# A change to a kernel

A Trainium2 kernel in raw Bass. Each change is traced through the code before it is run; then its result is given, and at the end why.

## The inputs

From the reference program:

~~~python
D_MODEL = 1024
BATCH = 1
SEQ = 256
DEPTH = 2
HEAD_DIM = 64
N_HEADS = D_MODEL // HEAD_DIM
ATTN_WIDTH = N_HEADS * HEAD_DIM
ATTN_SCALE = HEAD_DIM ** -0.5
N_MIXERS = 4
Q_BLOCK = 128
ROW_CHUNK = 128
REL_BUCKETS = 32
REL_MAX_DIST = 2048
DILATED_PAIRS = ((128, 1), (512, 4), (2048, 16))
SB_CLIP = 60.0
NSA_KV_HEADS = 4
NSA_GROUP = N_HEADS // NSA_KV_HEADS
NSA_KV_WIDTH = NSA_KV_HEADS * HEAD_DIM
NSA_CMP_LEN = 32
NSA_CMP_STRIDE = 16
NSA_CMP_HIDDEN = 256
NSA_SEL_BLOCK = 64
NSA_TOP_N = 16
NSA_WINDOW = 512
MOBA_BLOCK = 256
MOBA_TOP_K = 3
N_EXPERTS = 16
N_GROUPS = 4
EXPERTS_PER_GROUP = N_EXPERTS // N_GROUPS
MOE_TOP_K = 2
D_EXPERT = 256
MOE_BLOCK = 256
DEEPNORM_ALPHA = (2 * DEPTH) ** 0.25
DEEPNORM_BETA = (8 * DEPTH) ** -0.25
LN_EPS = 1e-5
NEG_INF = -1e30
FORCED_SCORE = 1e9
GROUP_HEADS = 4
GROUP_WIDTH = D_MODEL // N_GROUPS
HEAD_DIM_2 = GROUP_WIDTH // GROUP_HEADS
MIX_WIDTH = N_GROUPS * GROUP_WIDTH
CONV_WIDTH = 3
RWKV_DECAY_RANK = 64
RET_CHUNK = 128
def setup_inputs(seed=0):
    out = dict(first_inputs(seed))
    for name, value in second_inputs(seed + 1).items():
        if name != "x":
            out[name + "_2"] = value
    return out
def setup_inputs(seed=0):
    import zlib
    import numpy as np
    out = dict(_drawn_inputs(seed))
    spreads = {}
    factors = {'ffn1_norm_2': 3.624,
     'rwkv_w2_f_2': 8.0,
     'rwkv_w2_b_2': 8.0,
     'rwkv_a0_f_2': 4.785,
     'rwkv_a0_b_2': 4.973,
     'rwkv_a2_f_2': 4.368,
     'rwkv_a2_b_2': 4.38,
     'rwkv_k_k_2': 21.942,
     'rwkv_k_a_2': 5.891,
     'rwkv_lnx_g_2': 8.0,
     'rwkv_lnx_b_2': 30.454,
     'ret_gn_g_2': 7.527,
     'mla_q_a_norm_2': 8.0,
     'mla_kv_a_norm_2': 8.0,
     'ffn2_norm_2': 5.382,
     'final_norm_2': 8.29}
    for name, (base, spread) in spreads.items():
        noise = np.random.default_rng([zlib.crc32(name.encode()), seed]).standard_normal(out[name].shape)
        drawn = base * np.exp(spread * noise) if base else spread * noise
        out[name] = jnp.asarray(drawn.astype(out[name].dtype))
    for name, factor in factors.items():
        out[name] = (out[name] * factor).astype(out[name].dtype)
    return out
~~~

## The kernel

This version passes the check below. Parts that the changes do not touch are left out, as marked.

~~~python
from contextlib import ExitStack
import concourse.bass as bass
import numpy as np
from concourse import mybir
F32 = mybir.dt.float32
F32R = mybir.dt.float32r
I32 = mybir.dt.int32
U32 = mybir.dt.uint32
ALU = mybir.AluOpType
ACT = mybir.ActivationFunctionType
AX_X = mybir.AxisListType.X
P = 128
SEQ = 256
TILES = SEQ // P
D = 1024
KC = D // P
HD = 64
HEADS = 16
PAIRS = HEADS // 2
GROUPS = 3
# ... lines 21 to 26 left out
EUNIT = 2 * D
# ... lines 28 to 31 left out
SLOTS = 4
NEG = -1e30
SB_CLIP = 60.0
CH = 64
MIX_HEADS = 4
U_CHUNKS = 30
(U_CX, U_CB, U_CC, U_RQ, U_RK, U_RV, U_RG, U_QA, U_CKV, U_KR, U_R, U_K, U_V, U_WD, U_AD, U_GD) = (
    0, 2, 4, 6, 8, 10, 12, 14, 17, 18, 19, 21, 23, 25, 26, 27)
# ... lines 40 to 51 left out
def constants():
# ... lines 53 to 65 left out
    same = (r // HD) == (c // HD)
    out["ones_head"] = same * 1.0
    out["ones"] = np.ones((P, SEQ))
    out["sb_mask"] = (c > P - 1 - r) * 1.0
# ... lines 70 to 81 stand in the diff
    out["keep"] = np.tile(np.concatenate([t % CH != 0, t % CH != CH - 1])[None] * 1.0, (P, 1))
    inv_r = 10000.0 ** (-(np.arange(32, dtype=np.float32)) / np.float32(32))
    inv_m = 10000.0 ** (-(np.arange(16, dtype=np.float32)) / np.float32(16))
    out["inv"] = np.stack([np.tile(inv_r.astype(np.float32), 4), np.tile(inv_m.astype(np.float32), 8)], 1)
    out["eps"] = np.tile(np.array([[1e-5, 1e-6, 64e-5, 1.0, 0.0]]), (P, 1))
    dist = 255 - np.arange(3 * P)
# ... lines 88 to 94 left out
    half = lambda m: np.ascontiguousarray((m * 0x3F80).astype(np.uint16)).view(np.float32)
# ... lines 96 to 102 left out
    out["before"] = np.tile(lower4.reshape(1, 16), (P, 1))
# ... lines 104 to 107 left out
K_IOTA, K_SEL, K_ROW, K_TRI, K_ONE, K_GRP, N_PLACE = 0, 640, 656, 661, 725, 789, 795
def layout(inputs):
    f = {k: np.asarray(v) for k, v in inputs.items()}
    def rows(w):
# ... lines 112 to 190 left out
def build_kernel(nc, d, out):
    ctx = ExitStack()
    consts = constants()
    with ctx:
        def sb(name, shape, dt=F32):
            return ctx.enter_context(nc.sbuf_tensor(name, shape, dt))
        def sem(name):
            return ctx.enter_context(nc.semaphore(name))
        base = nc.sbuf_base + -nc.sbuf_base % 32
        def place(name, at, shape, dt=F32):
            return nc.alloc_sbuf_tensor_at(name, shape, dt, offset=base + 4 * at)
        n_tab = sum(consts[k].shape[1] for k in CONST_ORDER)
        plan, at = {}, 0
# ... lines 204 to 226 left out
        psum = ctx.enter_context(nc.psum_tensor("psum", [P, 8, 512], F32))
        rel_dram = nc.dram_tensor("rel_dram", [HEADS, GROUPS * 3 * P], F32, kind="Internal").ap()
        at, T = 0, {}
# ... lines 230 to 233 left out
        def carve(at, *shape):
            size = int(np.prod(shape))
            v = scratch[:, at:at + size]
            names = "abcd"[:len(shape)]
            if len(shape) == 1:
                return v
            return v.rearrange(f"p ({' '.join(names)}) -> p {' '.join(names)}",
                               **{n: s for n, s in zip(names[1:], shape[1:])})
# ... lines 242 to 323 left out
        def load_units(sp, units, n, floats, first_waits=None):
            r = sync_ring
            turns = n // SLOTS
            first = r.next
            lanes = [(first + k) % SLOTS for k in range(SLOTS)]
            def load(k, s, value, src):
                if not isinstance(value, int) or value > 0:
                    sp.wait_ge(ring_free[s], value)
                sp.dma_start(ring[:, s, 0:floats], src).then_inc(ring_full[s], 16)
# ... lines 333 to 339 left out
            if turns - start > 1:
                with sp.Fori(0, turns - start) as i:
                    for k, s in enumerate(lanes):
                        src = units[bass.ds(i * SLOTS + (start * SLOTS + k), 1)].rearrange("o p n -> (o p) n")
# ... lines 344 to 351 left out
        DIL_V = GROUPS
        def load_dilated(sp):
            for u in (0, DIL_V, 1, 2):
                src = d["dil_v"][0] if u == DIL_V else d["dil_qk"][0, u]
                sp.dma_start(ring[:, u, 0:unit_floats(u)], src).then_inc(ring_full[u], 16)
# ... lines 357 to 383 left out
        def act_split(j, i=0, floats=UNIT):
            s = (act_ring.next + j) % SLOTS
            nc.scalar.wait_ge(ring_full[s], i * 16 + 16 * (act_ring.count[s] + j // SLOTS + 1))
            nc.scalar.copy(ring_hi[:, s, 0:floats], ring[:, s, 0:floats]).then_inc(high_ready, 1)
# ... lines 388 to 400 left out
        def dve_add():
            nc.vector.wait_ge(acc_ready, dve_u.acc + 1)
            dve_u.acc += 1
            for t in range(TILES):
                nc.vector.tensor_tensor(x[:, t, :], x[:, t, :], acc[:, t, :], ALU.add).then_inc(acc_used, 1)
        def dve_norm(update, ln=False, rms=False, gain=None, turn=True, flip=False):
# ... lines 407 to 503 left out
        def pe_turn(rows, flip=False, counted=True, warm=0):
# ... lines 505 to 521 left out
                                last = nc.tensor.transpose(dst, src, T["ident"])
# ... lines 523 to 544 left out
        def pe_project_some(slots, units, first=True, last_units=True, ready=None, value=0):
# ... lines 546 to 561 left out
        def end_project(bank=0):
# ... lines 563 to 623 left out
        def act_glu(chunks, more=True):
# ... lines 625 to 643 left out
        def dve_glu(chunks, more=True):
# ... lines 645 to 854 left out
                v.tensor_scalar(diag[:, t, :], T["ident"], slot[:, t:t + 1], None, ALU.mult)
# ... lines 856 to 1116 left out
            def body(p, par, more):
                qk = lambda g: more and project_qk(p + 1, g)
                vv = lambda t: more and project_v(p + 1, t)
                scores(p, 0, par); scores(p, 1, par); qk(0)
                turn_probs(p, 0, par); scores(p, 2, par); vv(0)
                weigh(p, 0, par); turn_probs(p, 1, par); vv(1)
                scores(p, 3, par); weigh(p, 1, par); turn_probs(p, 2, par); qk(1)
                weigh(p, 2, par); turn_probs(p, 3, par); qk(2); weigh(p, 3, par)
# ... lines 1125 to 1187 left out
            def body(p, par, more, more2):
                vv = lambda t: more and take_v(p + 1, t, 1 - par)
                biased_max(p, 0, par); biased_max(p, 1, par)
                normalise(p, 0, par); normalise(p, 1, par); more and split(p + 1, 1)
                biased_max(p, 2, par); vv(0); normalise(p, 2, par); vv(1)
                biased_max(p, 3, par); normalise(p, 3, par); more and split(p + 1, 2)
                if more2:
                    split(p + 2, 0)
                    split(p + 2, DIL_V)
                if not more:
                    dve_split(0, floats=2 * D)
                    dve_output(0)
                v.wait_ge(o_ready, p + 1)
                dst = oT[:, bass.ds(p, 1), :].rearrange("p o (t n) -> p (o t) n", t=TILES)
                v.tensor_copy(dst, psum[:, 7, 0:SEQ].rearrange("p (t n) -> p t n", t=TILES)[:, :, ::-1])\
                 .then_inc(o_copied, 1)
# ... lines 1204 to 1226 left out
        def act_dilated():
            act = nc.scalar
            def take_qk(p, g, par):
# ... lines 1230 to 1232 left out
                act.copy(qk_sb[:, par, g, SEQ:2 * SEQ], psum[:, 0, SEQ:2 * SEQ]).then_inc(qk_copied, 1)
# ... lines 1234 to 1238 left out
            def take_probs(p, u, par):
                a, t = divmod(u, 2)
                act.wait_ge(probsT_ready, 4 * p + u + 1)
                src = psum[:, 5:7, :].rearrange("p b c -> p (b c)")[:, 0:GROUPS * width(t)]
                act.copy(probsT[:, a, unit_cols(t)], src).then_inc(probsT_copied, 1)
            def split(p, u):
                n = unit_floats(u)
                act.wait_ge(ring_full[u], 16 * p + 16)
                act.copy(unit_hi(u), ring[:, u, 0:n]).then_inc(high_ready, 1)
            def body(p, par, more, more2):
                qk = lambda g: more and take_qk(p + 1, g, 1 - par)
                exps(p, 0, par); exps(p, 1, par); more and split(p + 1, 1); qk(0)
                take_probs(p, 0, par); exps(p, 2, par); take_probs(p, 1, par); more and split(p + 1, 2)
                exps(p, 3, par); take_probs(p, 2, par); more2 and split(p + 2, 0); qk(1)
                more2 and split(p + 2, DIL_V)
                if not more:
                    act_split(0, floats=2 * D)
                    act_output(0, v_copied, TILES * PAIRS)
                take_probs(p, 3, par)
                qk(2)
# ... lines 1259 to 1274 left out
        def pool_rows(n, rows=2):
# ... lines 1276 to 1279 left out
        def pool_bias():
            pool = nc.gpsimd
            pool.wait_ge(rel_stored, 16)
            def load(p, par):
                for a in range(2):
                    src = bass.AP(tensor=rel_dram.tensor, offset=p * (2 * GROUPS * 3 * P) + a * GROUPS * 3 * P,
# ... lines 1286 to 1294 left out
        def pe_sticks():
# ... lines 1296 to 1310 left out
            def project_v(p):
# ... lines 1312 to 1314 left out
                for t in range(TILES):
                    for k in range(KC):
                        tok, cols = slice(t * P, (t + 1) * P), slice(k * 384 + 2 * P, k * 384 + 3 * P)
# ... lines 1318 to 1321 left out
            def scores(p, a):
# ... lines 1323 to 1328 left out
                first = pe.matmul(psum[:, 2 + a, 0:P], q[:, 0:P], k[:, P:SEQ], start=True, stop=True)
                if a == 0:
                    first.then_inc(ring_free[slots[p % SLOTS][0]], 1)
# ... lines 1332 to 1422 left out
        def act_sticks():
            act = nc.scalar
            def take_qk(p, par):
                act.wait_ge(qk_ready, GROUPS * PAIRS + p + 1)
                act.copy(sb_qk[:, par, :], psum[:, 0, :]).then_inc(qk_copied, 1)
# ... lines 1428 to 1449 left out
            for p in range(PAIRS):
                if p + 1 < PAIRS:
                    logs(p + 1)
                for a in range(2):
                    act.wait_ge(probsT_ready, 4 * PAIRS + p * 2 + (a + 1))
                    act.copy(sb_aT[:, a, :], psum[:, 4 + a, 0:3 * P]).then_inc(probsT_copied, 1)
# ... lines 1456 to 1465 left out
        uT = carve(0, 28, SEQ)
        rope = carve(20736, 4, SEQ)
        B0 = 28 * SEQ
# ... lines 1469 to 1476 left out
        M0 = B0 + 7680
# ... lines 1478 to 1480 left out
        ml_t = carve(B0 + 2560, MIX_HEADS, SEQ)
        ml_kr = carve(B0, 2, SEQ)
        ml_v = carve(M0 + 3584, TILES, SEQ)
# ... lines 1484 to 1498 stand in the diff
        rw_S = rowf[:, 1024:1536].rearrange("p (d n) -> p d n", d=4)
        rw_G = rowf[:, 1536:2048].rearrange("p (d n) -> p d n", d=4)
        rw_ks = uT[:, 16:18, :]
        rw_U = uT[:, U_WD:U_WD + 2, :].rearrange("p c n -> p (c n)").rearrange("p (d n) -> p d n", d=4)
        rw_Sc = carve(18 * SEQ, 4, HD)
        rw_PC = place("rw_PC", plan["PC"], [P, 4, 4])[:]
        rw_om = place("rw_om", plan["om"], [P, 2])[:]
        pr_lw, pr_a = carve(B0, 4, SEQ), carve(B0 + 1024, 4, SEQ)
        pr_L, pr_E1 = carve(B0 + 2048, 4, SEQ), carve(B0 + 3072, 4, SEQ)
# ... lines 1508 to 1523 left out
        rw_mats, rw_masked, rw_N, rw_T0 = sem("rw_mats"), sem("rw_masked"), sem("rw_N"), sem("rw_T0")
        rw_Yr, rw_Yc, rw_ZT, rw_Tn = sem("rw_Yr"), sem("rw_Yc"), sem("rw_ZT"), sem("rw_Tn")
        rw_BKr, rw_BKc = sem("rw_BKr"), sem("rw_BKc")
        rw_Gr, rw_Gc_v, rw_Gc_a = sem("rw_Gr"), sem("rw_Gc_v"), sem("rw_Gc_a")
# ... lines 1528 to 1534 stand in the diff
            return buf.unsqueeze(1)
        def col(l, c, n=1):
            return vec[:, l, c:c + n]
# ... lines 1538 to 1569 left out
        def pe_inputs(l):
            pe = nc.tensor
            def body(i, units, first, slots):
                for u in range(units):
                    s, turn = slots[u]
                    pe.wait_ge(low_ready, 4 * i + (base + first // 3 + u + 1))
                    for c in range(3):
                        m = 3 * u + c
                        if first + m >= 28:
                            continue
                        if m >= 4:
                            pe.wait_ge((u_copied_v, u_copied_a)[m % 2], 6 * i + 14 * l + (first + m - 4) // 2 + 1)
                        for k in range(KC):
                            cols = slice(k * 384 + c * P, k * 384 + (c + 1) * P)
                            last = products(psum[:, m % 4, 0:SEQ], ring_hi[:, s, cols], ring_lo[:, s, cols],
                                            xT_hi[:, k, :], xT_lo[:, k, :], start=(k == 0), stop=(k == KC - 1))
                        last.then_inc(u_ready, 1)
                    pe.matmul(psum[0:1, 4, 0:1], zero[:, 0:1], zero[:, 0:1], start=True, stop=True)\
                      .then_inc(ring_free[s], 1)
                n = min(3 * units, 28 - first)
                pe.wait_ge(u_copied_v, 6 * i + 14 * l + (first + n) // 2)
                pe.wait_ge(u_copied_a, 6 * i + 14 * l + (first + n) // 2)
# ... lines 1592 to 1596 left out
        def take_inputs(engine, copy, odd, copied, split, l):
            def body(i, n, first):
                for m in range(odd, n, 2):
                    engine.wait_ge(u_ready, 12 * i + 28 * l + first + m + 1)
                    dst = uT[:, first + m, :] if isinstance(i, int) else \
                        uT[:, bass.ds(i * 12 + m, 1), :].rearrange("p o n -> p (o n)")
                    copy(dst, psum[:, m % 4, 0:SEQ]).then_inc(copied, 1)
                    if n == 12 and m + 2 >= m // 3 * 3 + 3:
                        split(m // 3 + 2, i)
# ... lines 1606 to 1631 left out
        def pe_retention(l):
# ... lines 1633 to 1648 left out
            for h in range(MIX_HEADS):
                c, a = divmod(h, 2)
                rows = slice(a * HD, (a + 1) * HD)
# ... lines 1652 to 1666 left out
        def dve_retention(l):
# ... lines 1668 to 1674 left out
            v.tensor_tensor(rt_r, rt_r, rt_t, ALU.add).then_inc(rt_roped, 1)
            for h in range(MIX_HEADS):
                v.wait_ge(rt_scores, MIX_HEADS * l + h + 1)
                for kt in range(TILES):
                    at = h * 3 * P + (1 - kt) * P
# ... lines 1680 to 1697 left out
        def act_retention(l):
# ... lines 1699 to 1703 left out
            act.copy(rt_v.rearrange("p t n -> p (t n)"), psum[:, 2, :]).then_inc(rt_v_copied, 1)
            act.activation(ml_n, uT[:, U_QA:U_QA + 4, :], ACT.Square).then_inc(ml_squared, 1)
# ... lines 1706 to 1716 left out
        def pe_latent(l):
# ... lines 1718 to 1721 left out
            for h in range(MIX_HEADS):
                dst = slice(h % 2 * SEQ, (h % 2 + 1) * SEQ)
# ... lines 1724 to 1758 left out
        def act_latent(l):
            act = nc.scalar
            act.wait_ge(ml_qkv, l + 1)
            act.copy(ml_q, psum[:, 4:6, :].rearrange("p b (h n) -> p (b h) n", h=2)).then_inc(ml_q_copied, 1)
# ... lines 1763 to 1769 left out
            for h in range(MIX_HEADS):
                act.wait_ge(ml_pT_ready, MIX_HEADS * l + h + 1)
                act.copy(ml_pT[:, h, :, :].rearrange("p k n -> p (k n)"), psum[:, h, :]).then_inc(ml_pT_copied, 1)
        def dve_latent(l):
# ... lines 1774 to 1788 left out
            v.tensor_tensor(ml_q[RR], ml_q[RR], ml_t[RR], ALU.add).then_inc(ml_roped, 1)
# ... lines 1790 to 1804 left out
            v.wait_ge(ml_o, l + 1)
            v.tensor_copy(oT[:, 4:6, :], psum[:, 4:6, 0:SEQ]).then_inc(ml_done, 1)
# ... lines 1807 to 1814 stand in the diff
            pe.matmul(psum[:, 6, :], T["ones_head"], pr_t[:, 0:2, :].rearrange("p c n -> p (c n)"),
                      start=True, stop=True).then_inc(rw_knorm, 1)
            pe.wait_ge(rw_act, l + 1)
            for dd in range(2):
                rows = slice(dd * HD, (dd + 1) * HD)
                for c in range(2):
                    dst = slice(c * SEQ, (c + 1) * SEQ)
# ... lines 1822 to 1836 left out
            for c in range(2):
                for t in range(TILES):
                    last = pe.transpose(psum[:, 2, t * SEQ + c * P:t * SEQ + (c + 1) * P],
                                        uT[:, U_V + c, t * P:(t + 1) * P], T["ident"])
            last.then_inc(rw_vr, 1)
            pe_project_some(slots, (1, 2), first=False)
            end_project(3)
            pe.wait_ge(rw_prep, l + 1)
# ... lines 1845 to 1892 stand in the diff
                        n = 4 * dp + 2 * t + w
# ... lines 1894 to 1958 stand in the diff
            pe.matmul(psum[:, 7, :], T["ones_head"], pr_t2.rearrange("p c n -> p (c n)"), start=True, stop=True)\
              .then_inc(rw_css, 1)
            pe_project_some(slots, (3,), ready=(rw_half, rw_done), value=l + 1)
            end_project()
        pr_t2 = rw_G.rearrange("p d n -> p (d n)").rearrange("p (c n) -> p c n", c=2)
        def act_rwkv(l):
# ... lines 1965 to 1968 left out
            act.activation(uT[:, U_GD, :], uT[:, U_GD, :], ACT.Sigmoid).then_inc(rw_act, 1)
# ... lines 1970 to 1974 left out
            for dd in range(2):
                for c in range(2):
                    dp, src = 2 * dd + c, slice(c * SEQ, (c + 1) * SEQ)
                    act.activation(pr_lw[:, dp, :], psum[:, dd, src], ACT.Sigmoid, bias=col(l, V_W0 + dp))
                    last = act.activation(pr_a[:, dp, :], psum[:, 2 + dd, src], ACT.Sigmoid, bias=col(l, V_A0 + dp))
            last.then_inc(rw_sig, 1)
            act.wait_ge(rw_gr, l + 1)
            act.copy(rw_g.rearrange("p c n -> p (c n)"), psum[:, 0, :])
            act.wait_ge(rw_vr, l + 1)
            act.copy(rw_v.rearrange("p t n -> p (t n)"), psum[:, 2, :])
            act.wait_ge(rw_L, l + 1)
# ... lines 1986 to 2008 stand in the diff
            act.activation(rw_kk, psum[:, 7, :].rearrange("p (c n) -> p c n", c=2), ACT.Sqrt, bias=eps["gn"],
                           scale=1.0 / HD).then_inc(rw_cdev, 1)
        def dve_rwkv(l):
# ... lines 2012 to 2021 stand in the diff
            v.reciprocal(pr_t[:, 2:4, :], pr_t[:, 2:4, :])
            v.drain()
            v.tensor_tensor(rw_kk, rw_kk, pr_t[:, 2:4, :], ALU.mult)
            v.tensor_scalar(rw_om, col(l, V_KA, 2), -1.0, 1.0, ALU.mult, ALU.add)
# ... lines 2026 to 2046 left out
            for dd in range(2):
                a = pr_a[:, 2 * dd:2 * dd + 2, :]
                v.tensor_tensor(a, a, rw_kk, ALU.mult)
            tiles = lambda buf: buf.rearrange("p (t n) -> p t n", t=TILES)
            v.wait_ge(rw_exps, 3 * l + 1)
            v.drain()
# ... lines 2053 to 2059 stand in the diff
            v.wait_ge(rw_exps, 3 * l + 3)
            for dp in range(4):
                v.scalar_tensor_tensor(out=rw_AR[:, dp, :, 0, :], in0=tiles(rw_kk[:, dp % 2, :]), scalar=-1.0,
# ... lines 2063 to 2129 stand in the diff
                                   op0=ALU.mult, op1=ALU.add).then_inc(rw_cent, 1)
            v.wait_ge(rw_rk_sum, l + 1)
            v.tensor_tensor(rw_ks, psum[:, 6, :].rearrange("p (c n) -> p c n", c=2), uT[:, U_V:U_V + 2, :], ALU.mult)
            v.wait_ge(rw_cdev, l + 1)
            for c in range(2):
                v.reciprocal(rw_kk[:, c, :], rw_kk[:, c, :])
                v.drain()
                v.scalar_tensor_tensor(out=rw_y[:, c, :], in0=rw_y[:, c, :], scalar=col(l, V_LG + c),
                                       in1=rw_kk[:, c, :], op0=ALU.mult, op1=ALU.mult)
                v.drain()
                v.scalar_tensor_tensor(out=rw_y[:, c, :], in0=rw_y[:, c, :], scalar=col(l, V_LB + c),
                                       in1=rw_ks[:, c, :], op0=ALU.add, op1=ALU.add)
                v.drain()
                v.tensor_tensor(oT[:, 6 + c, :], rw_y[:, c, :], rw_g[:, c, :], ALU.mult)\
                 .then_inc((rw_half, rw_done)[c], 1)
# ... lines 2145 to 2153 left out
        def pool_second_block():
# ... lines 2155 to 2157 left out
            for l in range(DEPTH):
                if l:
                    pool.wait_ge(rw_done, l)
                pool.dma_start(small[:], d["small_w"][l]).then_inc(small_loaded, 16)
            pool.wait_ge(rw_done, DEPTH)
# ... lines 2163 to 2201 left out
        def act_second_block():
            act_rope_tables()
            for l in range(DEPTH):
# ... lines 2205 to 2212 left out
                nc.scalar.wait_ge(rw_done, l + 1)
# ... lines 2214 to 2314 left out
~~~

## The check

Each version is built for the chip and then run in the instruction-level simulator with its race detector on. The run must end, and the outputs must be finite and agree with the reference within bounds. A version can fail by a data race, a semaphore race, a deadlock, NaN or inf, wrong values, a read of memory that it has not written, or a refusal by the build. The simulator fills memory that was never written with NaN and refuses most reads of bytes that still belong to an earlier tile. The race detector takes semaphore waits and drains, with what follows from them, as order. Queue order serves between TensorE's matmuls and transposes, except in the row-tile case below; on another engine it does not order a compute instruction's write after an earlier compute instruction's read, whatever the distance. It also counts as data races, when nothing orders them, two engines on one PSUM bank and 32-partition quadrant, reads included; two matmuls from different row tiles of one tiling mode into one bank and quadrant; and two Pool instructions in which different Q7 cores both read or both write the same 16 partitions, the cores being counted from each operand's start partition. A wait on an engine's compute instruction covers its earlier compute instructions. Most reads of SBUF or PSUM bytes last written under another tensor's name are refused, padding included.

## Change 1, to the kernel above

~~~diff
--- before.py
+++ after.py
@@ -70,12 +70,13 @@
     gamma = 1.0 - 2.0 ** (-5.0 - np.arange(MIX_HEADS))
     dist = np.abs(np.arange(3 * P)[None, :] - P - r)
     out["decay"] = np.concatenate([g ** dist / 8.0 for g in gamma], 1)
-    out["tri"] = np.concatenate([same * (r < c), same * (r <= c), same * (r > c), same * (r >= c)], 1)
+    rh, ch = r % HD, np.arange(HD)[None, :]
+    out["tri"] = np.concatenate([rh < ch, rh <= ch, rh > ch, rh >= ch], 1) * 1.0
     levels = []
     for lower in (True, False):
         for lv in range(6):
             b = 1 << lv
-            a, z = (r, c) if lower else (c, r)
+            a, z = (rh, ch) if lower else (ch, rh)
             levels.append(((a // (2 * b)) == (z // (2 * b))) & (a // b % 2 == 1) & (z // b % 2 == 0))
     out["levels"] = np.concatenate(levels, 1) * 1.0
     t = np.arange(SEQ)
@@ -1484,15 +1485,15 @@
         ml_p = carve(B0 + 4096, MIX_HEADS, TILES, SEQ)
         ml_pT = carve(B0 + 1536, MIX_HEADS, TILES, SEQ)
         ml_m = carve(B0 + 3584, 4, 8)
-        rw_mb = carve(B0, 16, 4 * P)
+        rw_mb = carve(B0, 16, 4 * HD)
         rw_AR = carve(B0 + 8192, 4, TILES, 2, P)
         rw_B, rw_K = carve(B0 + 10240, 4, SEQ), carve(B0 + 11264, 4, SEQ)
         rw_g = carve(B0 + 12288, 2, SEQ)
         rw_y = carve(B0 + 12800, 2, SEQ)
-        rw_T, rw_TT = carve(0, 16, P), carve(2048, 16, P)
+        rw_T, rw_TT = carve(0, 16, HD), carve(2048, 16, HD)
         xT = place("xT_free", plan["xT_hi"], [P, KC, SEQ])
-        rw_Y = xT[:].rearrange("p k n -> p (k n)").rearrange("p (i n) -> p i n", i=16)
-        rw_BK = xT[:].rearrange("p k n -> p (k n)").rearrange("p (d t w n) -> p d t w n", d=4, t=TILES, w=2)
+        rw_Y = xT[:].rearrange("p k n -> p (k n)")[:, 0:16 * HD].rearrange("p (i n) -> p i n", i=16)
+        rw_BK = carve(B0 + 6144, 2048).rearrange("p (d t w n) -> p d t w n", d=4, t=TILES, w=2)
         rowf = rowv[:].rearrange("p k n -> p (k n)")
         rw_v = rowf[:, 0:512].rearrange("p (t n) -> p t n", t=TILES)
         rw_kk = rowf[:, 512:1024].rearrange("p (c n) -> p c n", c=2)
@@ -1528,7 +1529,7 @@
         rw_Ur, rw_Uc_v, rw_Uc_a = sem("rw_Ur"), sem("rw_Uc_v"), sem("rw_Uc_a")
         rw_yr, rw_Sr, rw_Sn = sem("rw_yr"), sem("rw_Sr"), sem("rw_Sn")
         rw_cent, rw_csq, rw_css, rw_cdev = sem("rw_cent"), sem("rw_csq"), sem("rw_css"), sem("rw_cdev")
-        rw_done, rw_T0s = sem("rw_done"), sem("rw_T0s")
+        rw_done, rw_y_taken = sem("rw_done"), sem("rw_y_taken")
         rw_gr, rw_vr, rw_half, rw_rk, rw_rk_sum = sem("rw_gr"), sem("rw_vr"), sem("rw_half"), sem("rw_rk"), sem("rw_rk_sum")
         final_ready = sem("final_ready")
         def both(buf):
@@ -1807,8 +1808,15 @@
         def cell(s):
             return [(d, c4, c4 // 2, c4 % 2) for d, c4 in ((0, s), (1, 3 - s))]
         def index(a, dp, t):
-            return 8 * a + 2 * dp + t
-        PAIRED = [i + 8 * a for i in range(8) for a in range(2)]
+            return 8 * (dp // 2) + 4 * a + 2 * (dp % 2) + t
+        def half(o):
+            return slice(o * HD, (o + 1) * HD)
+        def tiles_of(dd):
+            return slice(8 * dd, 8 * dd + 8)
+        CORNERS = ((0, 0), (1, 1), (0, 1), (1, 0))
+        G_BANK = (0, 7)
+        U_BANK = (1, 5)
+        Y_BANK_RW = (2, 7)
         def pe_rwkv(l):
             pe = nc.tensor
             pe.wait_ge(rw_ksq, l + 1)
@@ -1845,48 +1853,23 @@
             for dd in range(2):
                 for j in range(4):
                     dp, t = 2 * dd + j // 2, j % 2
-                    for a in range(2):
-                        rows = slice(a * HD, (a + 1) * HD)
-                        last = pe.matmul(psum[:, 2 * a + dd, j * P:(j + 1) * P], rw_AR[rows, dp, t, 0, :],
-                                         rw_B[rows, dp, t * P:(t + 1) * P], start=True, stop=True)
-                        if j == 3:
-                            last.then_inc(rw_N, 1)
-            pe.wait_ge(rw_T0, 4 * l + 4)
-            for m in range(0, 16, 2):
-                if m >= 4:
-                    pe.wait_ge(rw_masked, 16 * l + m - 2)
-                dp, t = m // 2 // 2, m // 2 % 2
-                for n, src in enumerate((rw_B, rw_K)):
-                    for a in range(2):
-                        rows = slice(a * HD, (a + 1) * HD)
-                        last = pe.matmul(psum[:, (m + a) % 4, n * SEQ:(n + 1) * SEQ], src[rows, dp, t * P:(t + 1) * P],
-                                         rw_AR[rows, dp, t, :, :].rearrange("p w n -> p (w n)"), start=True, stop=True)
-                        if n == 1:
-                            last.then_inc(rw_mats, 1)
+                    for a, o in CORNERS:
+                        tok = slice(t * P + o * HD, t * P + (o + 1) * HD)
+                        last = pe.matmul(psum[half(o), 2 * dd + a, j * HD:(j + 1) * HD], rw_AR[half(a), dp, t, 0, half(o)],
+                                         rw_B[half(a), dp, tok], start=True, stop=True)
+                last.then_inc(rw_N, 1)
+            def mats(dp):
+                for t in range(TILES):
+                    for n, src in enumerate((rw_B, rw_K)):
+                        for a, o in CORNERS:
+                            tok, at = slice(t * P + o * HD, t * P + (o + 1) * HD), t * SEQ + n * P
+                            dst = psum[half(o), a + 2 * (dp % 2), at:at + P].rearrange("p (w n) -> p w n", w=2)
+                            last = pe.matmul(dst, src[half(a), dp, tok], rw_AR[half(a), dp, t, :, half(o)],
+                                             start=True, stop=True)
+                last.then_inc(rw_mats, 1)
+            pe.wait_ge(rw_T0, 2 * l + 2)
+            mats(0); mats(1)
             pe.wait_ge(acc_used, 2 * pe_u.acc)
-            for lv in range(1, 6):
-                for g in range(4):
-                    if g == 0 and lv == 1:
-                        pe.wait_ge(rw_T0s, l + 1)
-                    if lv > 1:
-                        pe.wait_ge(rw_Tn, 20 * l + 4 * (lv - 2) + g + 1)
-                    for j in range(4):
-                        i = 4 * g + j
-                        last = pe.matmul(psum[:, g, j * P:(j + 1) * P], rw_mb[:, i, 0:P], rw_T[:, i, :],
-                                         start=True, stop=True)
-                    last.then_inc(rw_Yr, 1)
-                for g in range(4):
-                    pe.wait_ge(rw_Yc, 20 * l + 4 * (lv - 1) + g + 1)
-                    for j in range(4 if lv < 5 else 0):
-                        i = 4 * g + j
-                        last = pe.matmul(psum[:, 4 + g, j * P:(j + 1) * P], rw_TT[:, i, :], rw_Y[:, i, :],
-                                         start=True, stop=True)
-                    for j in range(4):
-                        i = 4 * g + j
-                        last = pe.matmul(psum[:, g, j * P:(j + 1) * P], rw_Y[:, i, :], rw_TT[:, i, :],
-                                         start=True, stop=True)
-                    last.then_inc(rw_ZT, 1)
-            pe.wait_ge(rw_Tn, 20 * (l + 1))
             for dp in range(4):
                 for t in range(TILES):
                     for w, src in enumerate((rw_B, rw_K)):
@@ -1894,65 +1877,118 @@
                         last = pe.transpose(psum[:, 4 + n // 4, n % 4 * P:(n % 4 + 1) * P],
                                             src[:, dp, t * P:(t + 1) * P], T["ident"])
             last.then_inc(rw_BKr, 1)
-            for s in range(4):
-                if s == 0:
-                    pe.wait_ge(rw_BKc, l + 1)
+            for dp in range(2, 4):
+                pe.wait_ge(rw_masked, 8 * l + 2 * (dp - 1))
+                mats(dp)
+            pe.wait_ge(rw_BKc, l + 1)
+            def level(lv):
+                first, final = lv == 1, lv == 5
+                def one(dst_bank, left, right, dd, a, o, j):
+                    i = 8 * dd + 4 * a + j
+                    return pe.matmul(psum[half(o), dst_bank, j * HD:(j + 1) * HD], left[half(o), i, 0:HD],
+                                     right[half(o), i, 0:HD], start=True, stop=True)
+                for dd in range(2):
+                    if first:
+                        pe.wait_ge(rw_masked, 8 * l + 4 * (dd + 1))
+                    else:
+                        pe.wait_ge(rw_Tn, 20 * l + 4 * (lv - 2) + 2 * dd + 3)
+                    for order in (((0, 0), (1, 1)), ((0, 1), (1, 0))):
+                        for j in range(4):
+                            for a, o in order:
+                                last = one((4 if first else 0) + 2 * dd + a, rw_mb, rw_T, dd, a, o, j)
+                    last.then_inc(rw_Yr, 1)
+                for dd in range(2):
+                    pe.wait_ge(rw_Yc, 10 * l + 2 * (lv - 1) + dd + 1)
+                    pe.wait_ge(rw_Tn, 20 * l + (dd + 1 if first else 4 * (lv - 2) + 2 * dd + 4))
+                    if final:
+                        for order in (((0, 0), (1, 1)), ((0, 1), (1, 0))):
+                            for j in range(4):
+                                for a, o in order:
+                                    last = one(4 + 2 * dd + a, rw_Y, rw_TT, dd, a, o, j)
+                    else:
+                        for a in range(2):
+                            for j in range(4):
+                                one(2 * dd + a, rw_TT, rw_Y, dd, a, 0, j)
+                                last = one(4 + 2 * dd + a, rw_Y, rw_TT, dd, a, 1, j)
+                            for j in range(4):
+                                one(2 * dd + a, rw_TT, rw_Y, dd, a, 1, j)
+                                last = one(4 + 2 * dd + a, rw_Y, rw_TT, dd, a, 0, j)
+                    last.then_inc(rw_ZT, 1)
+            for lv in range(1, 6):
+                level(lv)
+            pe.wait_ge(rw_Tn, 20 * (l + 1))
+            def v_of(t, c, a):
+                return rw_v[:, t, c * P + a * HD:c * P + (a + 1) * HD]
+            def each(s, body):
+                for c in range(2):
+                    for n in range(2):
+                        for dd, c4, t, o in cell(s):
+                            last = body(dd, 2 * dd + c, c, n if dd == 0 else 1 - n, t, o)
+                return last
+            def g_at(dd, o, c, a):
+                return psum[half(o), G_BANK[dd], c * P + a * HD:c * P + (a + 1) * HD]
+            def u_at(dd, o, c, a):
+                return psum[half(o), U_BANK[dd], c * P + a * HD:c * P + (a + 1) * HD]
+            def s_at(dd, c, a):
+                return psum[half(a), 3 + dd, c * HD:(c + 1) * HD]
+            def y_at(dd, c, a):
+                return psum[half(a), Y_BANK_RW[dd], SEQ + c * HD:SEQ + (c + 1) * HD]
+            def g_values(s):
+                return each(s, lambda dd, dp, c, a, t, o: pe.matmul(
+                    g_at(dd, o, c, a), rw_mb[half(o), index(a, dp, t), 2 * HD:3 * HD], v_of(t, c, a)[half(o)],
+                    start=c == 0 and a == dd, stop=s == 0, skip_group_check=True))
+            def g_state(s):
+                return each(s, lambda dd, dp, c, a, t, o: pe.matmul(
+                    g_at(dd, o, c, a), rw_AR[:, dp, t, 0, half(o)], rw_S[:, dp, half(a)], start=False, stop=True,
+                    skip_group_check=True))
+            def s_values(s):
+                return each(s, lambda dd, dp, c, a, t, o: pe.matmul(
+                    s_at(dd, c, a), rw_BK[half(o), dp, t, 1, half(a)], v_of(t, c, a)[half(o)], start=c == 0, stop=False,
+                    skip_group_check=True))
+            def s_updates(s):
+                return each(s, lambda dd, dp, c, a, t, o: pe.matmul(
+                    s_at(dd, c, a), rw_BK[half(o), dp, t, 0, half(a)], rw_U[half(o), dp, half(a)], start=False, stop=True,
+                    skip_group_check=True))
+            def u_solve(s):
+                return each(s, lambda dd, dp, c, a, t, o: pe.matmul(
+                    u_at(dd, o, c, a), rw_TT[half(o), index(a, dp, t), :], rw_G[half(o), dp, half(a)],
+                    start=True, stop=True))
+            def y_state(s):
+                return each(s, lambda dd, dp, c, a, t, o: pe.matmul(
+                    y_at(dd, c, a), rw_S[:, dp, half(a)], rw_AR[:, dp, t, 1, half(o)], start=c == 0, stop=False,
+                    skip_group_check=True))
+            def y_rest(s):
+                each(s, lambda dd, dp, c, a, t, o: pe.matmul(
+                    y_at(dd, c, a), v_of(t, c, a)[half(o)], rw_mb[half(o), index(a, dp, t), 3 * HD:4 * HD],
+                    start=s == 0 and c == 0, stop=False, skip_group_check=True))
+                return each(s, lambda dd, dp, c, a, t, o: pe.matmul(
+                    y_at(dd, c, a), rw_U[half(o), dp, half(a)], rw_mb[half(o), index(a, dp, t), HD:2 * HD],
+                    start=False, stop=True, skip_group_check=True))
+            for step in range(4):
+                if step == 0:
                     pe.wait_ge(rw_rk, l + 1)
                     pe.matmul(psum[:, 6, :], T["ones_head"], rw_ks.rearrange("p c n -> p (c n)"),
                               start=True, stop=True).then_inc(rw_rk_sum, 1)
+                    g_values(step).then_inc(rw_Gr, 1)
                 else:
-                    pe.wait_ge(rw_Sn, 4 * l + s)
-                for dd, c4, t, o in cell(s):
-                    tok = slice(o * HD, (o + 1) * HD)
-                    for c in range(2):
-                        dp = 2 * dd + c
-                        for a in range(2):
-                            i, hv = index(a, dp, t), slice(a * HD, (a + 1) * HD)
-                            dst = psum[tok, 0, dp * P + a * HD:dp * P + (a + 1) * HD]
-                            pe.matmul(dst, rw_AR[:, dp, t, 0, tok], rw_S[:, dp, hv], start=True, stop=False)
-                            last = pe.matmul(dst, rw_mb[:, i, 2 * P + o * HD:2 * P + (o + 1) * HD],
-                                             rw_v[:, t, c * P + a * HD:c * P + (a + 1) * HD], start=False, stop=True)
-                last.then_inc(rw_Gr, 1)
-                pe.wait_ge(rw_Gc_v, 4 * l + s + 1)
-                pe.wait_ge(rw_Gc_a, 4 * l + s + 1)
-                for dd, c4, t, o in cell(s):
-                    tok = slice(o * HD, (o + 1) * HD)
-                    for c in range(2):
-                        dp = 2 * dd + c
-                        for a in range(2):
-                            i, hv = index(a, dp, t), slice(a * HD, (a + 1) * HD)
-                            last = pe.matmul(psum[tok, 1, dp * P + a * HD:dp * P + (a + 1) * HD],
-                                             rw_TT[:, i, tok], rw_G[:, dp, hv], start=True, stop=True)
-                last.then_inc(rw_Ur, 1)
-                pe.wait_ge(rw_Uc_v, 4 * l + s + 1)
-                pe.wait_ge(rw_Uc_a, 4 * l + s + 1)
-                if s < 3:
-                    for dd, c4, t, o in cell(s):
-                        tok = slice(o * HD, (o + 1) * HD)
-                        for c in range(2):
-                            dp = 2 * dd + c
-                            for a in range(2):
-                                hv = slice(a * HD, (a + 1) * HD)
-                                dst = psum[hv, 3 + dd, c * HD:(c + 1) * HD]
-                                pe.matmul(dst, rw_BK[tok, dp, t, 0, hv], rw_U[tok, dp, hv], start=True, stop=False)
-                                last = pe.matmul(dst, rw_BK[tok, dp, t, 1, hv],
-                                                 rw_v[tok, t, c * P + a * HD:c * P + (a + 1) * HD],
-                                                 start=False, stop=True)
-                    last.then_inc(rw_Sr, 1)
-                for dd, c4, t, o in cell(s):
-                    tok = slice(o * HD, (o + 1) * HD)
-                    for c in range(2):
-                        dp = 2 * dd + c
-                        for a in range(2):
-                            i, hv = index(a, dp, t), slice(a * HD, (a + 1) * HD)
-                            dst = psum[hv, 2, dp * HD:(dp + 1) * HD]
-                            pe.matmul(dst, rw_S[:, dp, hv], rw_AR[:, dp, t, 1, tok], start=True, stop=False)
-                            pe.matmul(dst, rw_U[:, dp, hv], rw_mb[:, i, P + o * HD:P + (o + 1) * HD],
-                                      start=False, stop=False)
-                            last = pe.matmul(dst, rw_v[:, t, c * P + a * HD:c * P + (a + 1) * HD],
-                                             rw_mb[:, i, 3 * P + o * HD:3 * P + (o + 1) * HD], start=False, stop=True)
-                last.then_inc(rw_yr, 1)
-            pe.wait_ge(rw_Sn, 4 * (l + 1))
+                    pe.wait_ge(rw_Sn, 3 * l + step)
+                    g_state(step).then_inc(rw_Gr, 1)
+                if step < 3:
+                    s_values(step)
+                pe.wait_ge(rw_Gc_v, 4 * l + step + 1)
+                pe.wait_ge(rw_Gc_a, 4 * l + step + 1)
+                u_solve(step).then_inc(rw_Ur, 1)
+                if step:
+                    pe.wait_ge(rw_y_taken, 4 * l + step)
+                    y_state(step)
+                pe.wait_ge(rw_Uc_v, 4 * l + step + 1)
+                pe.wait_ge(rw_Uc_a, 4 * l + step + 1)
+                if step < 3:
+                    s_updates(step).then_inc(rw_Sr, 1)
+                y_rest(step).then_inc(rw_yr, 1)
+                if step < 3:
+                    g_values(step + 1)
+            pe.wait_ge(rw_y_taken, 4 * (l + 1))
             pe.matmul(psum[:, 5, :], T["ones_head"], rw_y.rearrange("p c n -> p (c n)"), start=True, stop=True)\
               .then_inc(rw_css, 1)
             pe.wait_ge(rw_csq, l + 1)
@@ -1986,23 +2022,25 @@
             act.activation(pr_E1, pr_L, ACT.Exp).then_inc(rw_exps, 1)
             act.activation(pr_E2, pr_L, ACT.Exp, scale=-1.0).then_inc(rw_exps, 1)
             act.activation(pr_E3, pr_lw, ACT.Exp).then_inc(rw_exps, 1)
-            for lv in range(1, 6):
-                for g in range(4):
-                    act.wait_ge(rw_Yr, 20 * l + 4 * (lv - 1) + g + 1)
-                    if lv > 1:
-                        act.wait_ge(rw_ZT, 20 * l + 4 * (lv - 2) + g + 1)
-                    act.copy(rw_Y[:, 4 * g:4 * g + 4, :].rearrange("p i n -> p (i n)"), psum[:, g, :])\
-                       .then_inc(rw_Yc, 1)
             act.wait_ge(rw_BKr, l + 1)
             act.copy(rw_BK.rearrange("p d t w n -> p (d t w n)"), psum[:, 4:8, :].rearrange("p b n -> p (b n)"))\
                .then_inc(rw_BKc, 1)
+            for lv in range(1, 6):
+                for dd in range(2):
+                    act.wait_ge(rw_Yr, 10 * l + 2 * (lv - 1) + dd + 1)
+                    if lv > 1:
+                        act.wait_ge(rw_ZT, 10 * l + 2 * (lv - 2) + dd + 1)
+                    bank = (4 if lv == 1 else 0) + 2 * dd
+                    act.copy(rw_Y[:, tiles_of(dd), :].rearrange("p (b i) n -> p b (i n)", b=2),
+                             psum[:, bank:bank + 2, 0:SEQ]).then_inc(rw_Yc, 1)
             for s in range(4):
                 dd, c4, t, o = cell(s)[1]
-                tok = slice(o * HD, (o + 1) * HD)
                 act.wait_ge(rw_Gr, 4 * l + s + 1)
-                act.copy(rw_G[tok, 2:4, :].rearrange("p d n -> p (d n)"), psum[tok, 0, 2 * P:4 * P]).then_inc(rw_Gc_a, 1)
+                act.copy(rw_G[half(o), 2:4, :].rearrange("p d n -> p (d n)"), psum[half(o), G_BANK[1], 0:SEQ])\
+                   .then_inc(rw_Gc_a, 1)
                 act.wait_ge(rw_Ur, 4 * l + s + 1)
-                act.copy(rw_U[tok, 2:4, :].rearrange("p d n -> p (d n)"), psum[tok, 1, 2 * P:4 * P]).then_inc(rw_Uc_a, 1)
+                act.copy(rw_U[half(o), 2:4, :].rearrange("p d n -> p (d n)"), psum[half(o), U_BANK[1], 0:SEQ])\
+                   .then_inc(rw_Uc_a, 1)
             act.wait_ge(rw_cent, l + 1)
             act.activation(pr_t2, rw_y, ACT.Square).then_inc(rw_csq, 1)
             act.wait_ge(rw_css, 2 * l + 2)
@@ -2012,10 +2050,9 @@
             v = nc.vector
             HALF = float(np.exp(-0.5))
             v.memset(rw_S, 0.0)
-            v.memset(rw_Sc, 0.0)
-            ident = T["ident"].unsqueeze(1).broadcast_to([P, 16, P])
-            v.tensor_copy(rw_T, ident)
-            v.tensor_copy(rw_TT, ident)
+            ident = [T["ident"][:, half(o)].unsqueeze(1).broadcast_to([P, 16, HD]) for o in range(2)]
+            v.tensor_tensor(rw_T, ident[0], ident[1], ALU.add)
+            v.tensor_tensor(rw_TT, ident[0], ident[1], ALU.add)
             v.wait_ge(rw_kdev, l + 1)
             v.tensor_scalar(pr_t[:, 2:4, :], pr_t[:, 2:4, :], 1e-12, None, ALU.max)
             v.drain()
@@ -2053,7 +2090,7 @@
             for dp in range(4):
                 v.tensor_tensor(rw_AR[:, dp, :, 1, :], tiles(uT[:, U_R + dp % 2, :]), tiles(pr_E1[:, dp, :]), ALU.mult)
                 end = CH - 1 if dp < 2 else 0
-                v.tensor_copy(rw_PC[:, dp, :], pr_E1[:, dp, end::CH])
+                v.tensor_copy(rw_PC[:, dp, :] if dp < 2 else rw_PC[:, dp, ::-1], pr_E1[:, dp, end::CH])
             v.wait_ge(rw_exps, 3 * l + 2)
             v.tensor_tensor(rw_B, pr_a, pr_E2, ALU.mult)
             v.tensor_tensor(rw_K, pr_kd, pr_E2, ALU.mult)
@@ -2063,67 +2100,66 @@
                                        in1=tiles(pr_E3[:, dp, :]), op0=ALU.mult, op1=ALU.mult)
             v.drain()
             v.sem_inc(rw_prep, 1)
-            lower = lambda lv, low: T["levels"][:, ((0 if low else 6) + lv) * P:((0 if low else 6) + lv + 1) * P]\
-                .bitcast(U32).unsqueeze(1).broadcast_to([P, 4, P])
-            for n, g in enumerate((0, 2, 1, 3)):
-                v.wait_ge(rw_N, 4 * l + n + 1)
-                v.copy_predicated(rw_T[:, 4 * g:4 * g + 4, :], lower(0, g % 2 == 0),
-                                  psum[:, g, :].rearrange("p (i n) -> p i n", i=4)).then_inc(rw_T0, 1)
+            def lower(lv, low):
+                at = ((0 if low else 6) + lv) * HD
+                return T["levels"][:, at:at + HD].bitcast(U32).unsqueeze(1).unsqueeze(1).broadcast_to([P, 2, 4, HD])
+            def couple(buf, dd):
+                return buf[:, tiles_of(dd), 0:HD].rearrange("p (b i) n -> p b i n", b=2)
+            def banks(b):
+                return psum[:, b:b + 2, 0:SEQ].rearrange("p b (i n) -> p b i n", i=4)
+            for dd in range(2):
+                v.wait_ge(rw_N, 2 * l + dd + 1)
+                v.copy_predicated(couple(rw_T, dd), lower(0, dd == 0), banks(2 * dd)).then_inc(rw_T0, 1)
             dve_add()
-            for m, i in enumerate(PAIRED):
-                dd = i % 8 // 4
-                v.wait_ge(rw_mats, 16 * l + m + 1)
-                v.tensor_tensor(rw_mb[:, i, :].rearrange("p (w n) -> p w n", w=2),
-                                psum[:, m % 4, :].rearrange("p (w n) -> p w n", w=2),
-                                T["tri"][:, dd * SEQ:(dd + 1) * SEQ].unsqueeze(1).broadcast_to([P, 2, SEQ]), ALU.mult)\
+            for m in range(8):
+                dp, a = divmod(m, 2)
+                dd, i = dp // 2, index(a, dp, 0)
+                v.wait_ge(rw_mats, 4 * l + dp + 1)
+                v.tensor_tensor(rw_mb[:, i:i + 2, :].rearrange("p i (n w) -> p (i n) w", n=2),
+                                psum[:, a + 2 * (dp % 2), :].rearrange("p (q w) -> p q w", q=4),
+                                T["tri"][:, dd * P:(dd + 1) * P].unsqueeze(1).broadcast_to([P, 4, P]), ALU.mult)\
                  .then_inc(rw_masked, 1)
             v.drain()
-            for g in range(4):
-                v.copy_predicated(rw_TT[:, 4 * g:4 * g + 4, :], lower(0, g % 2 == 1), rw_mb[:, 4 * g:4 * g + 4, 0:P])
-            v.drain()
-            v.sem_inc(rw_T0s, 1)
+            for dd in range(2):
+                v.copy_predicated(couple(rw_TT, dd), lower(0, dd == 1), couple(rw_mb, dd)).then_inc(rw_Tn, 1)
             for c in range(2):
                 last = v.scalar_tensor_tensor(out=rw_ks[:, c, :], in0=rw_ks[:, c, :], scalar=col(l, V_RK + c),
                                               in1=uT[:, U_R + c, :], op0=ALU.mult, op1=ALU.mult)
             last.then_inc(rw_rk, 1)
             for lv in range(1, 6):
-                for g in range(4):
-                    v.wait_ge(rw_ZT, 20 * l + 4 * (lv - 1) + g + 1)
+                for dd in range(2):
+                    v.wait_ge(rw_ZT, 10 * l + 2 * (lv - 1) + dd + 1)
                     if lv < 5:
-                        v.copy_predicated(rw_T[:, 4 * g:4 * g + 4, :], lower(lv, g % 2 == 0),
-                                          psum[:, 4 + g, :].rearrange("p (i n) -> p i n", i=4))
-                    v.copy_predicated(rw_TT[:, 4 * g:4 * g + 4, :], lower(lv, g % 2 == 1),
-                                      psum[:, g, :].rearrange("p (i n) -> p i n", i=4)).then_inc(rw_Tn, 1)
+                        v.copy_predicated(couple(rw_T, dd), lower(lv, dd == 0), banks(2 * dd)).then_inc(rw_Tn, 1)
+                    v.copy_predicated(couple(rw_TT, dd), lower(lv, dd == 1), banks(4 + 2 * dd)).then_inc(rw_Tn, 1)
             for s in range(4):
                 dd, c4, t, o = cell(s)[0]
-                tok = slice(o * HD, (o + 1) * HD)
                 v.wait_ge(rw_Gr, 4 * l + s + 1)
-                v.tensor_copy(rw_G[tok, 0:2, :].rearrange("p d n -> p (d n)"), psum[tok, 0, 0:2 * P]).then_inc(rw_Gc_v, 1)
+                v.tensor_copy(rw_G[half(o), 0:2, :].rearrange("p d n -> p (d n)"), psum[half(o), G_BANK[0], 0:SEQ])\
+                 .then_inc(rw_Gc_v, 1)
                 v.wait_ge(rw_Ur, 4 * l + s + 1)
-                v.tensor_copy(rw_U[tok, 0:2, :].rearrange("p d n -> p (d n)"), psum[tok, 1, 0:2 * P]).then_inc(rw_Uc_v, 1)
+                v.tensor_copy(rw_U[half(o), 0:2, :].rearrange("p d n -> p (d n)"), psum[half(o), U_BANK[0], 0:SEQ])\
+                 .then_inc(rw_Uc_v, 1)
                 if s < 3:
                     v.wait_ge(rw_Sr, 3 * l + s + 1)
-                    for dd, c4, t, o in cell(s):
-                        sc = rw_Sc[:, 2 * dd:2 * dd + 2, :]
-                        v.tensor_tensor(sc, sc, psum[:, 3 + dd, 0:2 * HD].rearrange("p (c n) -> p c n", c=2), ALU.add)
+                    for a in range(2):
+                        v.tensor_tensor(rw_Sc[half(a)].rearrange("p (d c) n -> p d c n", d=2),
+                                        rw_S[half(a), :, half(a)].rearrange("p (d c) n -> p d c n", d=2),
+                                        psum[half(a), 3:5, 0:P].rearrange("p d (c n) -> p d c n", c=2), ALU.add)
                     v.drain()
-                    for dd, c4, t, o in cell(s):
-                        sc = rw_Sc[:, 2 * dd:2 * dd + 2, :]
-                        v.tensor_tensor(sc, sc, rw_PC[:, 2 * dd:2 * dd + 2, c4:c4 + 1].broadcast_to([P, 2, HD]), ALU.mult)
-                    v.drain()
+                    for a in range(2):
+                        last = v.tensor_tensor(rw_S[half(a), :, half(a)], rw_Sc[half(a)],
+                                               rw_PC[half(a), :, s:s + 1].broadcast_to([HD, 4, HD]), ALU.mult)
+                    last.then_inc(rw_Sn, 1)
                 v.wait_ge(rw_yr, 4 * l + s + 1)
-                if s < 3:
-                    for a in range(2):
-                        hv = slice(a * HD, (a + 1) * HD)
-                        v.tensor_copy(rw_S[hv, :, hv], rw_Sc[hv, :, :])
                 for dd, c4, t, o in cell(s):
                     dst = rw_y[:, :, c4 * CH:(c4 + 1) * CH]
-                    src = psum[:, 2, 2 * dd * HD:(2 * dd + 2) * HD].rearrange("p (c n) -> p c n", c=2)
+                    src = psum[:, Y_BANK_RW[dd], SEQ:SEQ + P].rearrange("p (c n) -> p c n", c=2)
                     if s < 2:
                         last = v.tensor_copy(dst, src)
                     else:
                         last = v.tensor_tensor(dst, dst, src, ALU.add)
-                last.then_inc(rw_Sn, 1)
+                last.then_inc(rw_y_taken, 1)
             v.wait_ge(rw_css, 2 * l + 1)
             flat = lambda b: b.rearrange("p c n -> p (c n)")
             v.scalar_tensor_tensor(out=flat(rw_y), in0=psum[:, 5, :], scalar=-1.0 / HD, in1=flat(rw_y),
~~~

### Trace

1. Hunks in order.
- Constants: `tri` becomes [P, 4·HD] and `levels` [P, 12·HD], both keyed on `r % HD`.
- Carves: `rw_mb` is 16×256, `rw_T`/`rw_TT` are 16×64, `rw_Y` is the first 1024 floats of `xT`, and `rw_BK` moves to `carve(B0 + 6144, 2048)`.
- `rw_T0s` is replaced by `rw_y_taken`.
- New `index`, `half`, `CORNERS`, `G_BANK = (0, 7)`, `U_BANK = (1, 5)`, `Y_BANK_RW = (2, 7)`.
- `pe_rwkv`: 64×64 corner matmuls, the BK transposes moved early, a new `level`, new step helpers; `rw_N` 2 per layer, `rw_mats` 4, `rw_Yr`/`rw_ZT` 10, `rw_Sn` 3.
- `act_rwkv`: BK copy first, two-bank Y copies, G from bank 7, U from bank 5.
- `dve_rwkv`: identity built by add, `rw_Sc` memset dropped, reversed `rw_PC`, new `rw_Tn` increments, new state update.

2. `rw_Tn` is a semaphore whose increments changed place. Increments in one layer of `dve_rwkv`:
- `copy_predicated(couple(rw_TT, dd), lower(0, dd == 1), couple(rw_mb, dd)).then_inc(rw_Tn, 1)` for dd = 0, 1 gives values 1 and 2.
- Levels 1 to 4 run under `if lv < 5` and increment twice per dd (T, then TT), so 4 per level, 16 in all. Level 1 gives 3, 4, 5, 6; level 2 gives 7 to 10; level 3 gives 11 to 14; level 4 gives 15 to 18.
- Level 5 skips the `rw_T` copy and keeps only the TT copy, once per dd: 19 and 20.
The total is 2 + 16 + 2 = 20, which agrees with `20 * l` and `pe.wait_ge(rw_Tn, 20 * (l + 1))`.

3. Do the level waits name the right increments? At lv 2, dd 0 the first wait is 3 (T of dd 0, level 1) and dd 1 waits 5 (T of dd 1). The second waits are 4 and 6, the TT copies. At lv 5 they are 15, 17, 16, 18. At lv 1 they are 1 and 2. The Y matmuls at lv > 1 write banks 2dd+a, last read by the T copy that was waited for. The ZT matmuls write banks 4+2dd+a after the TT wait and after `rw_Yc`. Each write follows its reader.

4. Level 1 banks. Y goes to banks 4 to 7 after `pe.wait_ge(rw_BKc, l + 1)`, which covers the ScalarE read of `psum[:, 4:8, :]`. ZT at dd 0 writes banks 0, 1 after `rw_Tn` ≥ 1, which VectorE raises after all eight `rw_masked` reads of banks 0 to 3. `mats(2)` waits `rw_masked` 2 (m = 0, 1 read banks 0, 1) and `mats(3)` waits 4 (banks 2, 3). `mats(0)` waits `rw_T0` = 2l+2. Those orders hold.

5. Row tiles in the levels: a matmul with contraction `half(o)` writes partitions `half(o)`, so different row tiles land in different quadrants. In the N and `mats` matmuls the row tile is `half(a)` and the bank carries `a`, so a bank gets a single row tile. No collision comes from these.

6. Row tiles in the step loop. The Trainium skill, page "PSUM — Partial Sum Buffer", states that two TensorE writes from different row tiles of one tiling mode into one bank and quadrant collide. `cell(s)` gives (dd 0: o = s % 2) and (dd 1: o = (3 − s) % 2). `s_values` and `s_updates` contract over `half(o)` and write `psum[half(a), 3 + dd, ...]`, so o flips between steps on one bank. Between step 0's `s_updates` and step 1's `s_values` stands `pe.wait_ge(rw_Sn, 3*l + step)`, which follows the VectorE wait on `rw_Sr`. That closes bank 3 and 4. `y_rest` writes bank 2 (row tile o) and bank 7 columns 256 onward. Step s+1's `y_rest` follows `pe.wait_ge(rw_y_taken, 4*l + step)`, so bank 2 is ordered too.

7. Bank 7 is shared by G of dd 1 and y of dd 1. At step 0, dd 1 has o = 1, so `y_rest(0)` writes `psum[half(a), 7, 256:]` from rows 64 to 127, for both a. Next on the queue, with no wait, comes `g_values(1)`. At s = 1, dd 1 has c4 = 2, o = 0. It contracts `rw_mb[half(0), ...]` with `v_of(...)[half(0)]` and writes `psum[half(0), 7, 0:256]` from rows 0 to 63. Both are 64×64 tiles. So partitions 0 to 63 of bank 7 take `y_rest(0)` writes (a = 0) from row tile 64 and then `g_values(1)` writes from row tile 0. Is anything between them? Only `.then_inc(rw_yr, 1)` on the last y matmul, which PE does not wait for. Queue order does not serve across row tiles, so this pair is unordered.

8. A second conflict in the same place. After `v.wait_ge(rw_yr, 4*l + s + 1)` VectorE reads `psum[:, 7, SEQ:SEQ + P]` on all four quadrants. `g_values(1)` is issued right after the matmul that raises `rw_yr`, and writes bank 7 partitions 0 to 63 without waiting for `rw_y_taken`. The VectorE read waits only for `rw_yr`, which precedes `g_values(1)`. Neither side is ordered against the other. `g_state(1)` waits `rw_Sn`, raised before that read, and also writes bank 7. The ScalarE copy of `psum[half(o), 7, 0:SEQ]` at step 1 waits only `rw_Gr`, so it is a third party on the bank. The same skill page counts different columns of one bank and quadrant as a collision.

9. Earlier failures at build. `copy_predicated(couple(rw_TT), lower, couple(rw_mb))` has all SBUF inputs starting at partition 0, with three free dims. `tensor_tensor(rw_S[half(a)...], rw_Sc[half(a)], rw_PC[half(a)...])` starts both inputs at the same partition. The state add takes one PSUM input. `rw_PC[:, dp, ::-1]` uses a reversed step, a form `psum[...][:, :, ::-1]` already takes as a source; the Trainium skill lists step −1 among the VectorE strides. The tables shrink, so space is no issue. `skip_group_check` is a builder keyword that the Trainium skill does not describe.

10. Unwritten reads and the moved `rw_BK`. `rw_Sc` is now written by the add before its read. `rw_S` off-diagonal blocks stay at the memset zero. `rw_BK` spans B0+6144 to B0+8192, clear of `rw_mb` (to B0+4096) and `rw_AR`. The carves of `pr_E2`, `pr_E3`, `pr_kd` are in left-out lines; its write follows `rw_BKr`, after `rw_prep`, which comes after a drain. `dve_add` reads `x` and `acc` only. `g_values(0)` in banks 0 and 7 follows `rw_Tn` = 20, and the bank 6 write likewise.

11. Weighing. The semaphore counts agree, so a deadlock is not expected, and no build refusal shows in the printed lines. The first fault met is on bank 7 at the end of step 0 of layer 0: `g_values(1)` against `y_rest(0)` across row tiles, and against the VectorE read of y. It is unordered on every schedule. The forecast is a data race on a PSUM bank.

Verdict before the run: it fails with a data race (chance of passing: 3 in 100).

### Result

The version failed with a data race.

~~~text
PsumBankConflict: PSUM bank conflict (core 0): PE WRITE(psum) and the earlier PE WRITE(psum) both use PSUM bank 7, partitions 0-31, and nothing orders them: the earlier instruction is PE instruction #7526 and engine PE is only synchronized with PE instructions through #7502. PSUM collision: two Tensor Engine matmuls from different row tiles (stationary operands at SBUF partitions 64 and 0, tiling mode 64x64) write the same PSUM bank quadrant (partitions 0-63 and 0-63) without ordering. The PE array runs different row tiles of one tiling mode concurrently; on trn2 this is NRT error 1004 (PSUM_COLLISION) at 4 or more fp32 columns per matmul and silently wrong sums at 1-2 columns.
Prior Instruction I-8046 :  PE Matmult out=[dt.float32@psum_set+3904:[[4096, 64], [1, 64]]] in=[dt.float32@scratch_64_set+1419072:[[22016, 64], [1, 64]], dt.float32@scratch_64_set+1415808:[[22016, 64], [1, 64]]] start_tensor_calc=False stop_tensor_calc=True tile_size=(64, 64) tile_position=(64, 0)  update:S[rw_yr]++1
Current Instruction I-8048 :  PE Matmult out=[dt.float32@psum_set+3648:[[4096, 64], [1, 64]]] in=[dt.float32@rowv_60_set+320:[[2048, 64], [1, 64]], dt.float32@scratch_64_set+10624:[[22016, 64], [1, 64]]] start_tensor_calc=True stop_tensor_calc=False tile_size=(64, 64) tile_position=(0, 0) 
~~~

## Trying a fix

Step 7 found it: I-8046 is the last `y_rest(0)` matmul (`rw_yr`, row tile 64), I-8048 a `g_values(1)` matmul (row tile 0), both on bank 7. `Y_BANK_RW = (2, 7)` shares `G_BANK[1]`. Step 8's reads need separation too, so y takes bank 6 and the `rw_rk_sum` matmul moves behind the loop.

~~~diff
--- before.py
+++ after.py
@@ -1817,5 +1817,5 @@
         G_BANK = (0, 7)
         U_BANK = (1, 5)
-        Y_BANK_RW = (2, 7)
+        Y_BANK_RW = (2, 6)
         def pe_rwkv(l):
             pe = nc.tensor
@@ -1967,7 +1967,4 @@
             for step in range(4):
                 if step == 0:
-                    pe.wait_ge(rw_rk, l + 1)
-                    pe.matmul(psum[:, 6, :], T["ones_head"], rw_ks.rearrange("p c n -> p (c n)"),
-                              start=True, stop=True).then_inc(rw_rk_sum, 1)
                     g_values(step).then_inc(rw_Gr, 1)
                 else:
@@ -1990,4 +1987,7 @@
                     g_values(step + 1)
             pe.wait_ge(rw_y_taken, 4 * (l + 1))
+            pe.wait_ge(rw_rk, l + 1)
+            pe.matmul(psum[:, 6, :], T["ones_head"], rw_ks.rearrange("p c n -> p (c n)"),
+                      start=True, stop=True).then_inc(rw_rk_sum, 1)
             pe.matmul(psum[:, 5, :], T["ones_head"], rw_y.rearrange("p c n -> p (c n)"), start=True, stop=True)\
               .then_inc(rw_css, 1)
~~~

Bank 7 then holds only G of dd 1, whose row tile and quadrants both follow o. Bank 6 holds only y until `rw_y_taken` reaches 4(l + 1), and then the `rw_ks` sums, which VectorE reads after `rw_rk_sum`. All counts stay. `rw_ks` must survive the loop; `rw_Sc` and `rw_U` lie clear of it. The main risk is a fault later in the loop that the first one hid, such as mixed 128-row and 64-row matmuls or a left-out alias. Chance of passing: 82 in 100.

The patched version passed the check.

The run confirms that y of dd 1 in bank 6, with the `rw_rk_sum` matmul behind the loop, passes; the patched version was not run on a chip. This cures the fault, with no wait value changed. One sentence of the try is too wide: only the `g_values` matmuls of G take their row tile from o. Those of `g_state` contract over all 128 rows, which is another tiling mode, and only their output quadrants follow o. A PE wait for `rw_y_taken` before `g_values(step + 1)` would be another place for a fix; it was not run. No run tested either hunk alone.

## Why change 1 failed

The rule comes from the message and from the Trainium skill, page "PSUM — Partial Sum Buffer": different row tiles of one tiling mode may not write one bank and quadrant together. These matmuls have 64 columns, so by the message a chip that runs them together raises error 1004. Before the change, y lay in bank 2 and G in bank 0, and `rw_Sn`, raised after the y read, held back the next step's G matmuls.

The trace in hindsight. Step 7 decided it, and it holds.

Step 8's second fault, the VectorE read of y in bank 7 against `g_values` and `g_state`, was not reached by the failing run. The patched version does not have it, since y of dd 1 now sits in bank 6.

Step 10 rested on left-out carves of `pr_E2`, `pr_E3`, `pr_kd`, and step 9 left `skip_group_check` open. The run got past the build, and the patched version keeps both, so those doubts are settled for the simulator.

To carry over. When matmuls use different row tiles of one tiling mode, list the row tile and output partitions of the matmuls on each PSUM bank, across the step boundary too. Where the row tile changes within one tiling mode on one bank and quadrant, whatever the columns, the later matmul needs a wait that covers the earlier one or an explicit drain between them, or a separate bank or quadrant.
